# A change to a kernel

A Trainium2 kernel in raw Bass. Each change is traced through the code before it is run; then its result is given, and at the end why.

## The inputs

From the reference program:

~~~python
D_MODEL = 1024
BATCH = 1
SEQ = 128
DEPTH = 2
DEC_BATCH = 1
DEC_SEQ = 512
PAST_LEN = 128
GRID_W = 64
EPS = 1e-6
ROPE_THETA = 10000.0
ROPE_DIM = 32
Q_BLOCK = 128
F32 = jnp.float32
H_A = 4
DK_A = ROPE_DIM
DV_A = 2 * DK_A
W_A = H_A * DV_A
H_B = 8
NOPE_B = 64
ROPE_B = ROPE_DIM
DV_B = 64
W_B = H_B * DV_B
Q_RANK_B = 256
KV_RANK_B = 128
H_C = 4
DK_C = 64
DV_C = 64
W_QK_C = H_C * DK_C
W_C = H_C * DV_C
CONV_C = 3
CHUNK_C = 64
MIX_W = W_A + W_B + W_C
A_Q = 0
A_K = A_Q + H_A * 2 * DK_A
A_V = A_K + H_A * 2 * DK_A
B_QC = A_V + W_A
B_KVC = B_QC + Q_RANK_B
B_KR = B_KVC + KV_RANK_B
C_QKV = B_KR + ROPE_B
C_G = C_QKV + 2 * W_QK_C + W_C
C_BF = C_G + W_C
C_BB = C_BF + H_C
C_AF = C_BB + H_C
C_AB = C_AF + H_C
P_IN = C_AB + H_C
PEER_HEADS = 8
N_KEYS = 128
N_EXPERTS = N_KEYS * N_KEYS
PEER_TOPK = 16
PEER_DQ = 256
PEER_BLOCK = 128
kernel_name = 'hybrid_diffusion_prefix_step'
~~~

The reference program's inputs, by name, type and shape:

~~~text
x_prompt: float32 [1, 128, 1024]
x_sample: float32 [1, 512, 1024]
cache_a_k: float32 [1, 2, 128, 4, 2, 32]
cache_a_v: float32 [1, 2, 128, 4, 64]
cache_b_ckv: float32 [1, 2, 128, 128]
cache_b_krope: float32 [1, 2, 128, 32]
state_c_fwd: float32 [1, 2, 4, 64, 64]
state_c_bwd: float32 [1, 2, 4, 64, 64]
c: float32 [1, 1024]
c_ctx: float32 [1024]
w_mod: float32 [2, 1024, 6144]
b_mod: float32 [2, 6144]
g_norm1: float32 [2, 1024]
w_in: float32 [2, 1024, 2224]
lam_q1: float32 [2, 32]
lam_k1: float32 [2, 32]
lam_q2: float32 [2, 32]
lam_k2: float32 [2, 32]
g_subln: float32 [2, 64]
g_qc: float32 [2, 256]
w_uq: float32 [2, 256, 768]
g_kvc: float32 [2, 128]
w_ukv: float32 [2, 128, 1024]
conv_c: float32 [2, 3, 768]
a_log_f: float32 [2, 4]
a_log_b: float32 [2, 4]
dt_bias_f: float32 [2, 4]
dt_bias_b: float32 [2, 4]
g_onorm: float32 [2, 64]
w_out: float32 [2, 1024, 1024]
g_norm2: float32 [2, 1024]
w_pq: float32 [2, 1024, 2048]
peer_keys: float32 [2, 8, 2, 128, 128]
peer_u: float32 [2, 16384, 1024]
peer_v: float32 [2, 16384, 1024]
g_final: float32 [1024]
~~~

## The kernel

This version passes the check below. Parts that the changes do not touch are left out, as marked.

~~~python
import math
from contextlib import ExitStack
import numpy as np
import concourse.bass as bass
from concourse import mybir
F32 = mybir.dt.float32
U32 = mybir.dt.uint32
ALU = mybir.AluOpType
ACT = mybir.ActivationFunctionType
AX = mybir.AxisListType
P = 128
D, L = 1024, 2
LAYERS = L
KT = D // P
NT = 5
TOK = NT * P
EPS = 1e-6
QA, KA, VA, QC, KVC, KR, GATE, BF, TM = 0, 256, 512, 768, 1024, 1152, 1184, 1440, 1456
TM_CHUNKS = [(0, 512), (512, 1024), (1024, TM)]
FM_CHUNKS = [(0, 512), (512, 768)]
MOD_CHUNKS = 12
WCH = 512
LINE = 644
HA, HB, HC = 4, 8, 4
KEYS = 6 * P
NH, NK, TOPK = 8, 128, 16
SLOTS = NH * TOPK
RING = 8
R_SUB, R_QC, R_KVC, R_ON, R_LAM, R_ALOG, R_DT, R_LI, R_OFF, R_END = 0, 64, 320, 448, 512, 640, 648, 656, 658, 659
V_BMOD, V_G1, V_G2, V_CONV, V_END = 0, 48, 56, 64, 82
NEG = -3.0e38
def kcol(t):
    return 0 if t == 0 else P * (t + 1)
class Chain:
    def __init__(self, eng, sem):
        self.eng, self.sem, self.n = eng, sem, 0
    def mark(self, ins):
        self.n += 1
        ins.then_inc(self.sem, 1)
        return self.n
    def wait(self, n):
        self.eng.wait_ge(self.sem, n)
    def link(self, ins):
        self.wait(self.mark(ins))
# ... lines 45 to 49 left out
    def sem(self, name):
        if name not in self.sems:
            self.sems[name] = self.nc.alloc_semaphore(name)
        return self.sems[name]
    def sb(self, ctx, name, shape, dt=F32):
        return ctx.enter_context(self.nc.sbuf_tensor(name, shape, dt))
def bc(ap, axis, n):
    a = ap.unsqueeze(axis)
    shape = list(a.shape)
    shape[axis] = n
    return a.to_broadcast(shape)
def start(p):
    nc, d, sem = p.nc, p.d, p.sem
    with nc.Block() as block:
        @block.sync
        def _(sp):
            sp.dma_start(p.cons[:, :], d["consts"]).then_inc(sem("load_const"), 16)
            sp.dma_start(p.rope[:, :, :, :], d["rope"]).then_inc(sem("load_const"), 16)
            sp.dma_start(p.sc[:, :, :], d["cond"]).then_inc(sem("load_cond"), 16)
            sp.dma_start(p.x[:, 0, :], d["xp"]).then_inc(sem("load_const"), 16)
            sp.dma_start(p.x[:, 1:NT, :], d["xs"]).then_inc(sem("load_const"), 16)
            sp.wait_ge(sem("load_const"), 64)
        @block.scalar
        def _(act):
            act.wait_ge(sem("load_cond"), 16)
            nc.scalar.activation(p.sc[:, :, :], p.sc[:, :, :], ACT.Silu).then_inc(sem("silu_c"), 1)
            act.wait_ge(sem("silu_c"), 1)
def mod_and_project(p, lay):
    nc, d, sem = p.nc, p.d, p.sem
    ps = p.ps
# ... lines 80 to 90 left out
    def w_arrived(pe, c):
        pe.wait_ge(wsem[c % 3], 16 * (c // 3 + 1))
    with nc.Block() as block:
        @block.sync
        def _(sp):
            sp.dma_start(p.vec[:, :], d["vecs"][bass.ds(lay, 1)].rearrange("a p n -> p (a n)")).then_inc(sem("load_vec"), 16)
            sp.dma_start(p.row[:, :], d["rows"][bass.ds(lay, 1)].to_broadcast([P, R_END])).then_inc(sem("load_row"), 16)
            for c in range(n_chunks):
                if c >= MOD_CHUNKS + 3:
                    sp.wait_ge(sem("proj"), jobs_until[c - 3])
                elif c >= 3:
                    sp.wait_ge(sem("w_used"), c - 2)
                if c < MOD_CHUNKS:
                    src = d["w_mod"][bass.ds(lay, 1), :, :, c * WCH:(c + 1) * WCH]
                    w = WCH
                elif c < MOD_CHUNKS + len(TM_CHUNKS):
                    a, b = TM_CHUNKS[c - MOD_CHUNKS]
                    src = d["w_in_tm"][bass.ds(lay, 1), :, :, a:b]
                    w = b - a
                else:
                    a, b = FM_CHUNKS[c - MOD_CHUNKS - len(TM_CHUNKS)]
                    src = d["w_in_fm"][bass.ds(lay, 1), :, :, a:b]
                    w = b - a
                sp.dma_start(p.wring[:, c % 3, :, 0:w], src.rearrange("a p k n -> p (a k) n")).then_inc(wsem[c % 3], 16)
        @block.scalar
        def _(act):
            for t in range(NT):
                if t >= 1:
                    act.wait_ge(sem("square1"), t)
                nc.scalar.activation(p.junk[:, :], p.x[:, t, :], ACT.Square,
                                     accum_out=p.ss1[:, t:t + 1]).then_inc(sem("square1"), 1)
            act.wait_ge(sem("square1"), NT)
            nc.scalar.activation(p.rt1[:, 0:NT], p.ss1[:, 0:NT], ACT.Sqrt, bias=p.eps[:, 0:1],
                                 scale=1.0 / D).then_inc(sem("root1"), 1)
            for j, (kind, c, i, a, b) in enumerate(jobs):
                if j % 2 == 0:
                    act.wait_ge(sem("proj"), j + 1)
                    dst, src = proj_evac(p, j, kind, i, a, b)
                    nc.scalar.activation(dst, src, ACT.Copy).then_inc(sem("proj_out_act"), 1)
        @block.vector
        def _(dve):
            own = Chain(dve, sem("dve_mod"))
# ... lines 133 to 142 stand in the diff
                                                    in1=bc(p.vec[:, V_G1:V_G1 + 8], 2, 2), op0=ALU.add, op1=ALU.mult))
            own.link(nc.vector.scalar_tensor_tensor(out=p.A2[:, :, :], in0=p.mod[:, 32:40, :], scalar=1.0,
                                                    in1=bc(p.vec[:, V_G2:V_G2 + 8], 2, 2), op0=ALU.add, op1=ALU.mult))
            def scaled(t):
                if t >= 2:
                    dve.wait_ge(sem("turned1"), t - 1)
                nc.vector.tensor_scalar(p.xn[:, t % 2, :], p.x[:, t, :], p.rt1[:, t:t + 1], None,
                                        ALU.mult).then_inc(sem("scaled1"), 1)
            scaled(0)
            for t in range(NT):
# ... lines 153 to 156 left out
                for k in range(KT):
                    nc.vector.tensor_scalar(p.hT[:, k, t * P:(t + 1) * P],
                                            ps[1 + 2 * (t % 2) + k // 4][:, (k % 4) * P:(k % 4 + 1) * P],
                                            p.A1[:, k, g:g + 1], p.mod[:, k, g:g + 1],
                                            ALU.mult, ALU.add).then_inc(sem("h_ready"), 1)
            for j, (kind, c, i, a, b) in enumerate(jobs):
                if j % 2 == 1:
                    dve.wait_ge(sem("proj"), j + 1)
                    dst, src = proj_evac(p, j, kind, i, a, b)
# ... lines 166 to 179 stand in the diff
                    pe.wait_ge(sem("h_ready"), KT * (t - 1))
                for k in range(KT):
                    last = nc.tensor.transpose(ps[1 + 2 * (t % 2) + k // 4][:, (k % 4) * P:(k % 4 + 1) * P],
                                               p.xn[:, t % 2, k * P:(k + 1) * P], p.ident)
                last.then_inc(sem("turned1"), 1)
            chunk = -1
            for j, (kind, c, i, a, b) in enumerate(jobs):
                if c != chunk:
                    w_arrived(pe, c)
                    chunk = c
                if j == 0:
                    pe.wait_ge(sem("h_ready"), KT * NT)
# ... lines 192 to 194 left out
                for k in range(KT):
                    if kind == "tm":
                        last = nc.tensor.matmul(bank[:, 0:b - a], p.hT[:, k, i * P:(i + 1) * P],
                                                p.wring[:, c % 3, k, 0:b - a], start=(k == 0), stop=(k == KT - 1))
                    else:
                        lo, hi = (0, P) if i == 0 else (P, TOK)
                        last = nc.tensor.matmul(bank[:, 0:hi - lo], p.wring[:, c % 3, k, b * P:(b + 1) * P],
                                                p.hT[:, k, lo:hi], start=(k == 0), stop=(k == KT - 1))
# ... lines 203 to 210 left out
def conv(p):
    nc, sem, ps = p.nc, p.sem, p.ps
    with nc.Block() as block:
        @block.vector
        def _(dve):
            own = Chain(dve, sem("dve_conv"))
            for pair in range(3):
                for tap in range(3):
                    for b in (2 * pair, 2 * pair + 1):
                        w = p.vec[:, V_CONV + 3 * b + tap:V_CONV + 3 * b + tap + 1]
                        x = p.qkvT[:, b, tap:tap + LINE - 2]
                        if tap == 0:
                            n = own.mark(nc.vector.tensor_scalar(p.convd[:, b, :], x, w, None, ALU.mult))
                        else:
                            own.wait(6 * pair + 2 * tap - 1 + b % 2)
                            n = own.mark(nc.vector.scalar_tensor_tensor(
                                out=p.convd[:, b, :], in0=x, scalar=w, in1=p.convd[:, b, :],
                                op0=ALU.mult, op1=ALU.add))
        @block.scalar
        def _(act):
            for b in range(6):
                act.wait_ge(sem("dve_conv"), 6 * (b // 2) + 5 + b % 2)
                nc.scalar.activation(p.convd[:, b, :], p.convd[:, b, :], ACT.Silu).then_inc(sem("conv_silu"), 1)
            nc.scalar.activation(p.proj[:, :, GATE:BF], p.proj[:, :, GATE:BF], ACT.Silu).then_inc(sem("gate_silu"), 1)
            act.wait_ge(sem("gate_silu"), 1)
            for t in range(NT):
                for h, (a, b) in enumerate(((0, 512), (512, 768))):
                    act.wait_ge(sem("conv_turned"), 2 * t + h + 1)
                    nc.scalar.activation(p.qkv[:, t, a:b], ps[(2 * t + h) % 8][:, 0:b - a],
                                         ACT.Copy).then_inc(sem("qkv_out"), 1)
        @block.tensor
        def _(pe):
            for t in range(NT):
                lo = 0 if t == 0 else 130 + P * (t - 1)
                for h, (a, b) in enumerate(((0, 4), (4, 6))):
                    j = 2 * t + h
                    pe.wait_ge(sem("conv_silu"), b)
                    if j >= 8:
                        pe.wait_ge(sem("qkv_out"), j - 7)
                    for k in range(a, b):
                        last = nc.tensor.transpose(ps[j % 8][:, (k - a) * P:(k - a + 1) * P],
                                                   p.convd[:, k, lo:lo + P], p.ident)
                    last.then_inc(sem("conv_turned"), 1)
def delta(p, lay):
    nc, sem, ps = p.nc, p.sem, p.ps
    steps = [(0, 0)] + [(t, NT - t) for t in range(1, NT)]
# ... lines 257 to 261 left out
    with nc.Block() as block:
        @block.sync
        def _(sp):
            sp.wait_ge(sem("states_zero"), 1)
            sp.wait_ge(sem("step0"), 1)
            sp.wait_ge(sem("step1"), 1)
            for d, name in enumerate(("sf", "sb")):
                sp.dma_start(p.d["out_" + name][bass.ds(lay, 1)].rearrange("l h d v -> d (l h) v"),
                             p.state[:, d, :, :]).then_inc(sem("store"), 16)
            sp.wait_ge(sem("store"), 32)
            for d, name in enumerate(("sf", "sb")):
                sp.dma_start(p.state[:, d, :, :],
                             p.d["in_" + name][bass.ds(lay, 1)].rearrange("l h d v -> d (l h) v")).then_inc(sem("load_state"), 16)
        @block.gpsimd
        def _(pool):
            nc.gpsimd.memset(p.state[:, :, :, :], 0.0).then_inc(sem("states_zero"), 1)
            for s in range(NT):
                for lvl in range(7):
                    for d in range(2):
                        pool.wait_ge(sem(f"lt_ready{d}"), s + 1)
                        n = 7 * s + lvl
                        if n >= 2:
                            pool.wait_ge(sem(f"t1{d}"), n - 1)
                        nc.gpsimd.tensor_tensor(p.mlt[:, d, lvl_buf(n), :, :], p.lt[:, d, :, :],
                                                bc(p.lmask[:, d, lvl, :], 1, HC), ALU.mult).then_inc(sem(f"mlt{d}"), 1)
        @block.scalar
        def _(act):
# ... lines 289 to 324 left out
            nc.scalar.activation(p.sso[:, :, :], p.sso[:, :, :], ACT.Sqrt, bias=p.eps[:, 0:1],
                                 scale=1.0 / 64).then_inc(sem("root_o"), 1)
        @block.vector
        def _(dve):
# ... lines 329 to 425 left out
        def _(pe):
# ... lines 427 to 434 left out
            for s in range(NT):
                for d in range(2):
                    t = tile_of(s, d)
                    B = ps[4 * d:4 * d + 4]
# ... lines 439 to 442 left out
                    for h in range(HC):
                        mm = nc.tensor.transpose(B[3][0:64, h * P:(h + 1) * P], p.qkv[:, t, 64 * h:64 * h + 64], p.ident)
# ... lines 445 to 448 left out
                    for h in range(HC):
                        mm = nc.tensor.matmul(B[1][:, h * P:(h + 1) * P], p.bet[:, t, 4 * d + h:4 * d + h + 1].to_broadcast([P, P]),
                                              p.ident, start=True, stop=True)
                    mm.then_inc(sem(f"rows{d}"), 1)
                for d in range(2):
                    B = ps[4 * d:4 * d + 4]
# ... lines 455 to 458 left out
                    for h in range(HC):
                        mm = nc.tensor.matmul(B[3][:, h * P:(h + 1) * P], p.kT[:, d, h * P:(h + 1) * P],
                                              p.qT[:, d, h * P:(h + 1) * P], start=True, stop=True)
                    mm.then_inc(sem(f"kk{d}"), 1)
                for lvl in range(7):
                    for d in range(2):
                        B = ps[4 * d:4 * d + 4]
# ... lines 466 to 475 left out
                    for d in range(2):
                        B = ps[4 * d:4 * d + 4]
# ... lines 478 to 487 left out
                for d in range(2):
                    B = ps[4 * d:4 * d + 4]
# ... lines 490 to 498 left out
                for d in range(2):
                    B = ps[4 * d:4 * d + 4]
# ... lines 501 to 506 left out
                for d in range(2):
                    B = ps[4 * d:4 * d + 4]
# ... lines 509 to 520 left out
    nc, d, sem, ps = p.nc, p.d, p.sem, p.ps
# ... lines 522 to 525 left out
        for half in range(2):
# ... lines 527 to 543 left out
    at = {job: j for j, job in enumerate(jobs)}
# ... lines 545 to 562 left out
        def _(pool):
            nc.gpsimd.memset(p.krp[:, :, 0:64], 0.0).then_inc(sem("pads"), 1)
            nc.gpsimd.memset(p.ckr[:, 0:64], 0.0).then_inc(sem("pads"), 1)
# ... lines 566 to 678 left out
def attend(p):
    nc, sem, ps = p.nc, p.sem, p.ps
# ... lines 681 to 697 left out
    A, B = 32.0 ** -0.5, 96.0 ** -0.5
    with nc.Block() as block:
        @block.tensor
        def _(pe):
# ... lines 702 to 720 left out
            def turn(o):
# ... lines 722 to 726 left out
                src = p.prob[:, (n - 1) % 4, :]
# ... lines 728 to 749 left out
        def _(act):
# ... lines 751 to 762 left out
            for m in range(len(maps) + 4):
                if m < len(maps):
# ... lines 765 to 771 left out
                    sc = p.score2(s, nk)
                    nc.scalar.activation(p.prob[:, m % 4, 0:nk], sc, ACT.Exp, bias=p.nmax[:, m % 4:m % 4 + 1],
                                         scale=B if i is None else A, accum_out=p.esum[:, m % 4:m % 4 + 1]).then_inc(sem("a_exp"), 1)
# ... lines 775 to 777 left out
            nc.scalar.activation(p.ssa[:, :, :], p.ssa[:, :, :], ACT.Sqrt, bias=p.eps[:, 0:1],
                                 scale=1.0 / 64).then_inc(sem("root_a"), 1)
        @block.vector
        def _(dve):
# ... lines 782 to 794 left out
            def weigh(o):
# ... lines 796 to 841 left out
def project_out(p, lay):
    nc, d, sem, ps = p.nc, p.d, p.sem, p.ps
# ... lines 844 to 847 left out
    with nc.Block() as block:
        @block.sync
        def _(sp):
            load_weights_out(p, sp, lay, range(0, 2))
        @block.tensor
        def _(pe):
# ... lines 854 to 884 left out
        def _(act):
# ... lines 886 to 893 left out
            for t in range(NT):
# ... lines 895 to 897 left out
                nc.scalar.activation(p.rt1[:, t:t + 1], p.ss1[:, t:t + 1], ACT.Sqrt, bias=p.eps[:, 0:1], scale=1.0 / D).then_inc(sem("root2"), 1)
            for t in range(NT):
                act.wait_ge(sem("h2_turned"), t + 1)
                for h in range(2):
                    nc.scalar.activation(p.h2T[:, 4 * h:4 * h + 4, t * P:(t + 1) * P],
                                         ps[h].rearrange("p (k n) -> p k n", k=4), ACT.Copy).then_inc(sem("h2T_out"), 1)
        @block.vector
        def _(dve):
            own = Chain(dve, sem("dve_out"))
            for u, (v, g, half) in enumerate(units):
                if u >= 2:
                    dve.wait_ge(sem("row_mm"), u - 1)
                nc.vector.tensor_tensor(p.diag4[:, u % 2, :].rearrange("p (k n) -> p k n", k=4), bc(p.ident, 1, 4),
                                        bc(vecs[v][:, 4 * half:4 * half + 4, g], 2, P), ALU.mult).then_inc(sem("diag2"), 1)
            dve.wait_ge(sem("row_out"), len(units))
            def norm(t):
# ... lines 914 to 918 left out
                nc.vector.tensor_tensor(p.mixed[:, t, :], p.mixed[:, t, :], p.rows[:, 2, g, :], ALU.add).then_inc(sem("h2_ready"), 1)
            for t in range(NT):
                g = 0 if t == 0 else 1
                for c in range(2):
                    j = 2 * t + c
                    cols = slice(c * 512, c * 512 + 512)
                    dve.wait_ge(sem("wout_mm"), j + 1)
                    own.link(nc.vector.tensor_tensor(p.gated[:, cols], ps[4 + j % 4], p.rows[:, 0, g, cols], ALU.mult))
                    nc.vector.tensor_tensor(p.x[:, t, cols], p.x[:, t, cols], p.gated[:, cols], ALU.add).then_inc(sem("res1"), 1)
# ... lines 928 to 930 left out
def load_weights_out(p, sp, lay, chunks):
    for c in chunks:
# ... lines 933 to 937 left out
        src = p.d["w_out"] if c < 2 else p.d["w_pq"]
        a = WCH * (c if c < 2 else c - 2)
        sp.dma_start(p.wring2[:, c % 2, :, :], src[bass.ds(lay, 1), :, :, a:a + WCH].rearrange("l p k n -> p (l k) n")).then_inc(p.sem(f"load_v{c % 2}"), 16)
def route(p, lay):
    nc, d, sem, ps = p.nc, p.d, p.sem, p.ps
    C = 4
# ... lines 944 to 949 left out
    at = {job: j for j, job in enumerate(jobs)}
    with nc.Block() as block:
        @block.sync
        def _(sp):
            sp.dma_start(p.keysT[:, :], d["keysT"][bass.ds(lay, 1)].rearrange("l p n -> p (l n)")).then_inc(sem("load_keys"), 16)
            load_weights_out(p, sp, lay, range(2, 6))
        @block.tensor
        def _(pe):
            for j, (kind, c, i, g) in enumerate(jobs):
                if j >= 8:
                    pe.wait_ge(sem("r_out"), j - 7)
                b = ps[j % 8]
                if kind == "q":
                    if (i, g) == (0, 0):
                        pe.wait_ge(sem(f"load_v{c % 2}"), 16 * (2 + c // 2))
                    lo, hi = (0, P) if g == 0 else (P, TOK)
                    for k in range(KT):
                        last = nc.tensor.matmul(b[:, 0:hi - lo], p.wring2[:, c % 2, k, i * P:(i + 1) * P], p.h2T[:, k, lo:hi],
                                                start=(k == 0), stop=(k == KT - 1))
                    last.then_inc(sem("pq_mm"), 1)
                else:
                    if i == 0:
                        pe.wait_ge(sem("load_keys"), 16)
                        pe.wait_ge(sem("r_out"), at[("q", c, 3, 1)] + 1)
# ... lines 974 to 978 left out
        def _(act):
            for j, (kind, c, i, g) in enumerate(jobs):
                b = ps[j % 8]
                if kind == "q":
                    act.wait_ge(sem("pq_mm"), 8 * c + 2 * i + g + 1)
                    if c >= 2 and (i, g) == (0, 0):
                        act.wait_ge(sem("sc_mm"), NT * (c - 1))
                    lo, hi = (0, P) if g == 0 else (P, TOK)
                    nc.scalar.activation(p.qpT[:, c % 2, i, lo:hi], b[:, 0:hi - lo], ACT.Copy).then_inc(sem("r_out"), 1)
# ... lines 988 to 1047 stand in the diff
            free = pool.alloc_register("rows_free")
            pool.reg_mov(free, 1)
            staged = pool.alloc_register("halves_staged")
            pool.reg_mov(staged, 1)
# ... lines 1052 to 1063 stand in the diff
                        if s > 0:
                            row_is_free()
# ... lines 1066 to 1140 stand in the diff
        @block.scalar
        def _(act):
            for t in range(NT):
                if t >= 1:
                    act.wait_ge(sem("square_f"), t)
                nc.scalar.activation(p.junk[:, :], p.x[:, t, :], ACT.Square, accum_out=p.ss1[:, t:t + 1]).then_inc(sem("square_f"), 1)
            act.wait_ge(sem("square_f"), NT)
            nc.scalar.activation(p.rt1[:, 0:NT], p.ss1[:, 0:NT], ACT.Sqrt, bias=p.eps[:, 0:1], scale=1.0 / D).then_inc(sem("root_f"), 1)
        @block.vector
        def _(dve):
            dve.wait_ge(sem("root_f"), 1)
            nc.vector.reciprocal(p.rt1[:, 0:NT], p.rt1[:, 0:NT]).then_inc(sem("recip_f"), 1)
            dve.wait_ge(sem("recip_f"), 1)
            dve.wait_ge(sem("load_gf"), 16)
            for t in range(NT):
                nc.vector.scalar_tensor_tensor(out=p.x[:, t, :], in0=p.x[:, t, :], scalar=p.rt1[:, t:t + 1], in1=p.tmp[:, :],
                                               op0=ALU.mult, op1=ALU.mult).then_inc(sem("y_ready"), 1)
        @block.sync
        def _(sp):
            sp.dma_start(p.tmp[:, :], d["g_final"].to_broadcast([P, D])).then_inc(sem("load_gf"), 16)
            sp.wait_ge(sem("y_ready"), 1)
            sp.dma_start(d["yp"], p.x[:, 0, :]).then_inc(sem("store_y"), 16)
            sp.wait_ge(sem("y_ready"), NT)
            sp.dma_start(d["ys"], p.x[:, 1:NT, :]).then_inc(sem("store_y"), 16)
            sp.wait_ge(sem("store_y"), 32)
def build(nc, dram, stop=None, dumps=None):
    p = Prog(nc, dram)
    with ExitStack() as ctx:
        p.psall = ctx.enter_context(nc.psum_tensor("psall", [P, 8 * 512], F32))
        p.ps = [p.psall[:, 512 * i:512 * i + 512] for i in range(8)]
        p.score2 = lambda s, nk: p.psall[:, 512 * s:512 * s + nk]
        sb = p.sb
        p.x = sb(ctx, "x", [P, NT, D])
        p.cons = sb(ctx, "cons", [P, CONS])
        p.rope = sb(ctx, "rope", [P, 2, 4, 32])
        p.sc = sb(ctx, "sc", [P, KT, 2])
        p.vec = sb(ctx, "vec", [P, V_END])
        p.row = sb(ctx, "row", [P, R_END])
# ... lines 1179 to 1184 left out
        p.ident = p.cons[:, 0:P]
# ... lines 1186 to 1188 left out
        p.io16 = p.cons[:, 18 * P:18 * P + 16]
# ... lines 1190 to 1199 left out
        if stop is None:
            p.tmp = sb(ctx, "tmp", [P, D])
            finish(p)
def layer(p, lay, stop, dumps):
    nc, sb = p.nc, p.sb
    def at(name):
        if stop != name:
            return False
        for n, ap in dumps(p).items():
            nc.sync.dma_start(p.d[n], ap).then_inc(p.sem("dump"), 16)
            nc.sync.wait_ge(p.sem("dump"), 16 * (1 + list(dumps(p)).index(n)))
        return True
    with ExitStack() as whole:
        p.mixed = sb(whole, "mixed", [P, NT, D])
        with ExitStack() as c1:
            p.proj = sb(c1, "proj", [P, NT, TM])
            with ExitStack() as c2:
                p.qkv = sb(c2, "qkv", [P, NT, 768])
                with ExitStack() as c3:
                    p.qkvT = sb(c3, "qkvT", [P, 6, LINE])
# ... lines 1220 to 1225 stand in the diff
                            return
                    with ExitStack() as c4:
                        p.convd = sb(c4, "convd", [P, 6, LINE - 2])
                        conv(p)
                        if at("conv"):
                            return
                with ExitStack() as c3:
# ... lines 1233 to 1249 left out
                    p.X = sb(c3, "X", [P, 2, HC, P])
# ... lines 1251 to 1266 left out
            with ExitStack() as c2:
# ... lines 1268 to 1274 left out
                with ExitStack() as c3:
# ... lines 1276 to 1289 left out
                    prepare_attention(p, lay)
                with ExitStack() as c3:
# ... lines 1292 to 1297 left out
                    p.r01 = sb(c3, "r01", [P, 2])
                    p.ssa = sb(c3, "ssa", [P, NT, 4])
                    p.gsub = sb(c3, "gsub", [P, 64])
                    attend(p)
                    if at("attend"):
                        return
        p.gt2 = sb(whole, "gt2", [P, 2, D])
# ... lines 1305 to 1312 stand in the diff
                p.diag4 = sb(c2, "diag4", [P, 2, 512])
                p.gated = sb(c2, "gated", [P, D])
# ... lines 1315 to 1347 stand in the diff
    i = np.arange(P)
    c = np.zeros((P, CONS), np.float32)
    c[:, 0:P] = np.eye(P)
    c[:, P:2 * P] = 1.0
    upper = (i[:, None] <= i[None, :]).astype(np.float32)
    c[:, 2 * P:3 * P] = upper
    c[:, 3 * P:4 * P] = upper.T
# ... lines 1355 to 1372 left out
def lay_out(i):
# ... lines 1374 to 1386 left out
    rows = np.concatenate([f["g_subln"], f["g_qc"], f["g_kvc"], f["g_onorm"]] + lam
# ... lines 1388 to 1390 left out
    cons, rope = constants()
# ... lines 1392 to 1424 left out
~~~

## The check

Each version is built for the chip and then run in the instruction-level simulator with its race detector on. The run must end, and the outputs must be finite and agree with the reference within bounds. A version can fail by a data race, a semaphore race, a deadlock, NaN or inf, wrong values, a read of memory that it has not written, or a refusal by the build. The simulator fills memory that was never written with NaN and refuses most reads of bytes that still belong to an earlier tile. The race detector takes semaphore waits and drains, with what follows from them, as order. Queue order serves between TensorE's matmuls and transposes, except in the row-tile case below; on another engine it does not order a compute instruction's write after an earlier compute instruction's read, whatever the distance. It also counts as data races, when nothing orders them, two engines on one PSUM bank and 32-partition quadrant, reads included; two matmuls from different row tiles of one tiling mode into one bank and quadrant; and two Pool instructions in which different Q7 cores both read or both write the same 16 partitions, the cores being counted from each operand's start partition. A wait on an engine's compute instruction covers its earlier compute instructions. Most reads of SBUF or PSUM bytes last written under another tensor's name are refused, padding included.

## Change 1, to the kernel above

~~~diff
--- before.py
+++ after.py
@@ -133,10 +133,15 @@
             nc.vector.memset(p.qkvT[:, :, 0:1], 0.0)
             nc.vector.memset(p.qkvT[:, :, 129:131], 0.0)
             nc.vector.memset(p.qkvT[:, :, LINE - 1:LINE], 0.0)
+            for c in range(MOD_CHUNKS):
+                dve.wait_ge(sem("w_used"), c + 1)
+                if c >= 2:
+                    dve.wait_ge(sem("mod_turned"), c - 1)
+                nc.vector.tensor_copy(p.mrow[0:2, c % 2, :], ps[5 + c % 2][0:2, :]).then_inc(sem("mod_row"), 1)
             dve.wait_ge(sem("root1"), 1)
             own.link(nc.vector.reciprocal(p.rt1[:, 0:NT], p.rt1[:, 0:NT]))
             dve.wait_ge(sem("load_vec"), 16)
-            dve.wait_ge(sem("w_used"), MOD_CHUNKS)
+            dve.wait_ge(sem("mod_turned"), MOD_CHUNKS)
             own.link(nc.vector.tensor_tensor(p.mod[:, :, :], ps[0][:, 0:96].rearrange("p (n g) -> p n g", g=2),
                                              bc(p.vec[:, V_BMOD:V_BMOD + 48], 2, 2), ALU.add))
             own.mark(nc.vector.scalar_tensor_tensor(out=p.A1[:, :, :], in0=p.mod[:, 8:16, :], scalar=1.0,
@@ -166,14 +171,22 @@
                     nc.vector.tensor_copy(dst, src).then_inc(sem("proj_out_dve"), 1)
         @block.tensor
         def _(pe):
-            for c in range(MOD_CHUNKS):
-                w_arrived(pe, c)
-                for b in range(4):
-                    col = 2 * (4 * c + b)
+            for c in range(MOD_CHUNKS + 1):
+                if c < MOD_CHUNKS:
+                    w_arrived(pe, c)
+                    if c >= 2:
+                        pe.wait_ge(sem("mod_row"), c - 1)
                     for k in range(KT):
-                        last = nc.tensor.matmul(ps[0][:, col:col + 2], p.wring[:, c % 3, k, b * P:(b + 1) * P],
-                                                p.sc[:, k, :], start=(k == 0), stop=(k == KT - 1))
-                last.then_inc(sem("w_used"), 1)
+                        last = nc.tensor.matmul(ps[5 + c % 2][0:2, :], p.sc[:, k, :], p.wring[:, c % 3, k, :],
+                                                start=(k == 0), stop=(k == KT - 1))
+                    last.then_inc(sem("w_used"), 1)
+                if c >= 1:
+                    pe.wait_ge(sem("mod_row"), c)
+                    for b in range(4):
+                        col = 2 * (4 * (c - 1) + b)
+                        last = nc.tensor.transpose(ps[0][:, col:col + 2], p.mrow[0:2, (c - 1) % 2, b * P:(b + 1) * P],
+                                                   p.ident[0:2, 0:2])
+                    last.then_inc(sem("mod_turned"), 1)
             for t in range(NT):
                 pe.wait_ge(sem("scaled1"), t + 1)
                 if t >= 2:
@@ -988,60 +1001,71 @@
                 else:
                     act.wait_ge(sem("sc_mm"), NT * c + i + 1)
                     nc.scalar.activation(p.sub[:, i, 512 * c:512 * c + 512], b, ACT.Copy).then_inc(sem("r_out"), 1)
-            for t in range(NT):
-                act.wait_ge(sem("centred"), t + 1)
-                nc.scalar.activation(p.gat[:, t, :], p.gat[:, t, :], ACT.Exp).then_inc(sem("gate_exp"), 1)
-        @block.vector
-        def _(dve):
-            own = Chain(dve, sem("dve_route"))
-            def top16(src, n, val, idx):
-                for half in range(2):
-                    lo, hi = 8 * half, 8 * half + 8
-                    for r in range(n):
-                        m = own.mark(nc.vector.max(val(r)[:, lo:hi], src(r)))
-                    own.wait(m)
-                    for r in range(n):
-                        own.mark(nc.vector.max_index(idx(r)[:, lo:hi], val(r)[:, lo:hi], src(r)))
-                    if half == 0:
-                        for r in range(n):
-                            m = own.mark(nc.vector.match_replace(src(r), val(r)[:, lo:hi], src(r), NEG))
-                    own.wait(own.n)
-            for t in range(NT):
-                dve.wait_ge(sem("r_out"), at[("s", C - 1, t, 0)] + 1)
-                top16(lambda r: p.sub[:, t, r * P:(r + 1) * P], 16, lambda r: p.tv[:, r, :], lambda r: p.ti[:, r, :])
-                own.link(nc.vector.tensor_copy(p.tf[:, :, :], p.ti[:, :, :]))
-                cand = p.sub[:, t, :].rearrange("p (h i j) -> p h i j", h=NH, i=TOPK)
-                tv = p.tv[:, :, :].rearrange("p (h s) k -> p h s k", s=2)
-                tf = p.tf[:, :, :].rearrange("p (h s) k -> p h s k", s=2)
-                own.link(nc.vector.tensor_tensor(cand, bc(tv[:, :, 0, :], 3, TOPK), bc(tv[:, :, 1, :], 2, TOPK), ALU.add))
-                top16(lambda r: p.sub[:, t, r * 256:(r + 1) * 256], NH, lambda r: p.bv[:, r, :], lambda r: p.bi[:, r, :])
-                own.mark(nc.vector.tensor_scalar(p.bij[:, 0, :, :], p.bi[:, :, :], 4, None, ALU.logical_shift_right))
-                own.link(nc.vector.tensor_scalar(p.bij[:, 1, :, :], p.bi[:, :, :], 15, None, ALU.bitwise_and))
-                own.link(nc.vector.tensor_copy(p.bf[:, :, :, :], p.bij[:, :, :, :]))
-                pick = cand
-                for s in range(2):
-                    own.link(nc.vector.tensor_tensor(pick, bc(p.bf[:, s, :, :], 3, TOPK), p.io16.unsqueeze(1).unsqueeze(1).to_broadcast([P, NH, TOPK, TOPK]), ALU.is_equal))
-                    own.link(nc.vector.tensor_tensor(pick, pick, bc(tf[:, :, s, :], 2, TOPK), ALU.mult))
-                    own.link(nc.vector.tensor_reduce(p.ex[:, s, :, :], pick, AX.X, ALU.add))
-                own.link(nc.vector.scalar_tensor_tensor(out=p.ex[:, 0, :, :], in0=p.ex[:, 0, :, :], scalar=128.0, in1=p.ex[:, 1, :, :],
-                                                        op0=ALU.mult, op1=ALU.add))
-                own.mark(nc.vector.tensor_scalar(p.eidx[:, t, :], p.ex[:, 0, :, :].rearrange("p h k -> p (h k)"),
-                                                 p.row[:, R_OFF:R_OFF + 1], None, ALU.add))
-                gat = p.gat[:, t, :].rearrange("p (h k) -> p h k", h=NH)
-                nc.vector.tensor_tensor(gat, p.bv[:, :, :], p.bv[:, :, 0:1].to_broadcast([P, NH, TOPK]), ALU.subtract).then_inc(sem("centred"), 1)
-                dve.wait_ge(sem("gate_exp"), t + 1)
-                own.link(nc.vector.tensor_reduce(p.gs[:, :], gat, AX.X, ALU.add))
-                own.link(nc.vector.reciprocal(p.gs[:, :], p.gs[:, :]))
-                own.link(nc.vector.tensor_tensor(gat, gat, bc(p.gs[:, :], 2, TOPK), ALU.mult))
 def experts(p, lay):
     nc, d, sem, ps = p.nc, p.d, p.sem, p.ps
     H = RING
-    def tiles(eng, body):
-        with eng.Fori(0, NH) as h:
-            body(0, 0, h, h)
-        with eng.Fori(1, NT) as t:
-            with eng.Fori(0, NH) as h:
-                body(t, 1, h, t * NH + h)
+    a, b = (0, 1)
+    def tile(ap, t):
+        return ap[:, t, :] if type(t) is int else ap[:, bass.ds(t, 1), :].rearrange("p a n -> p (a n)")
+    def route_piece(dve, steps, i, t, h):
+        v = nc.vector
+        row = [p.r_sub[:, 0:NK], p.r_sub[:, NK:2 * NK]]
+        def step():
+            dve.wait_ge(sem("piece"), steps)
+            dve.reg_add(steps, steps, 1)
+        def mark(ins):
+            ins.then_inc(sem("piece"), 1)
+        step()
+        if i == 0:
+            mark(v.tensor_copy(p.r_sub[:, :], tile(p.sub, t)[:, bass.ds(h * 2 * NK, 2 * NK)]))
+        elif i in (1, 3):
+            c = slice(0, 8) if i == 1 else slice(8, 16)
+            v.max(p.r_top[:, a, c], row[a])
+            mark(v.max(p.r_top[:, b, c], row[b]))
+        elif i in (2, 4):
+            c = slice(0, 8) if i == 2 else slice(8, 16)
+            v.max_index(p.r_ix[:, a, c], p.r_top[:, a, c], row[a])
+            mark(v.max_index(p.r_ix[:, b, c], p.r_top[:, b, c], row[b]))
+            if i == 2:
+                step()
+                v.match_replace(row[a], p.r_top[:, a, c], row[a], NEG)
+                mark(v.match_replace(row[b], p.r_top[:, b, c], row[b], NEG))
+        elif i == 5:
+            v.tensor_tensor(p.r_cand[:, :].rearrange("p (i j) -> p i j", i=TOPK), bc(p.r_top[:, a, :], 2, TOPK),
+                            bc(p.r_top[:, b, :], 1, TOPK), ALU.add)
+            mark(v.tensor_copy(p.r_ixf[:, :, :], p.r_ix[:, :, :]))
+        elif i in (6, 9):
+            c = slice(0, 8) if i == 6 else slice(8, 16)
+            mark(v.max(p.r_best[:, c], p.r_cand[:, :]))
+        elif i in (7, 10):
+            c = slice(0, 8) if i == 7 else slice(8, 16)
+            mark(v.max_index(p.r_pos[:, c], p.r_best[:, c], p.r_cand[:, :]))
+        elif i == 8:
+            mark(v.match_replace(p.r_cand[:, :], p.r_best[:, 0:8], p.r_cand[:, :], NEG))
+        elif i == 11:
+            v.tensor_scalar(p.r_ij[:, a, :], p.r_pos[:, :], 4, None, ALU.logical_shift_right)
+            mark(v.tensor_scalar(p.r_ij[:, b, :], p.r_pos[:, :], 15, None, ALU.bitwise_and))
+        elif i == 12:
+            v.tensor_tensor(p.r_gate[:, :], p.r_best[:, :], p.r_best[:, 0:1].to_broadcast([P, TOPK]),
+                            ALU.subtract).then_inc(sem("centred"), 1)
+            mark(v.tensor_copy(p.r_ijf[:, :, :], p.r_ij[:, :, :]))
+        elif i == 13:
+            v.tensor_tensor(p.r_pick[:, a, :, :], bc(p.r_ijf[:, a, :], 2, TOPK), bc(p.io16, 1, TOPK), ALU.is_equal)
+            mark(v.tensor_tensor(p.r_pick[:, b, :, :], bc(p.r_ijf[:, b, :], 2, TOPK), bc(p.io16, 1, TOPK), ALU.is_equal))
+        elif i == 14:
+            mark(v.tensor_tensor(p.r_pick[:, :, :, :], p.r_pick[:, :, :, :], bc(p.r_ixf[:, :, :], 2, TOPK), ALU.mult))
+        else:
+            mark(v.tensor_reduce(p.r_ex[:, :, :], p.r_pick[:, :, :, :], AX.X, ALU.add))
+            dve.wait_ge(sem("gate_exp"), t * NH + h + 1)
+            step()
+            v.reciprocal(p.r_gs[:, 0:1], p.r_gs[:, 1:2])
+            mark(v.scalar_tensor_tensor(out=p.r_e[:, :], in0=p.r_ex[:, a, :], scalar=float(NK), in1=p.r_ex[:, b, :],
+                                        op0=ALU.mult, op1=ALU.add))
+            step()
+            cols = bass.ds(h * TOPK, TOPK)
+            v.tensor_scalar(tile(p.eidx, t)[:, cols], p.r_e[:, :], p.row[:, R_OFF:R_OFF + 1], None,
+                            ALU.add).then_inc(sem("routed"), 1)
+            mark(v.tensor_scalar(tile(p.gat, t)[:, cols], p.r_gate[:, :], p.r_gs[:, 0:1], None, ALU.mult))
     with nc.Block() as block:
         @block.gpsimd
         def _(pool):
@@ -1052,12 +1076,12 @@
             def row_is_free():
                 pool.wait_ge(sem("row_free"), free)
                 pool.reg_add(free, free, 1)
-            def head(t, g, h, n):
+            def head(t, h, n):
                 for half in range(2):
                     row_is_free()
-                    cols = bass.ds(h * TOPK + half * H, H)
-                    e = p.eidx[:, t, cols] if g == 0 else p.eidx[:, bass.ds(t, 1), cols].rearrange("p a n -> p (a n)")
-                    nc.gpsimd.tensor_copy(p.stage[:, half, :], e).then_inc(sem("staged"), 1)
+                    if half == 0:
+                        pool.wait_ge(sem("routed"), n + 1)
+                    nc.gpsimd.tensor_copy(p.stage[:, half, :], tile(p.eidx, t)[:, bass.ds(h * TOPK + half * H, H)]).then_inc(sem("staged"), 1)
                     pool.wait_ge(sem("staged"), staged)
                     pool.reg_add(staged, staged, 1)
                     for s in range(H):
@@ -1066,75 +1090,96 @@
                         nc.gpsimd.indirect_dma_start(out=p.uv[:, s, :], out_offset=None, in_=d["peer_uv"],
                                                      in_offset=bass.IndirectOffsetOnAxis(ap=p.stage[:, half, s:s + 1], axis=0)
                                                      ).then_inc(sem(f"row_in{s}"), 16)
-            tiles(pool, head)
+            with pool.Fori(0, NT) as t:
+                with pool.Fori(0, NH) as h:
+                    head(t, h, t * NH + h)
         @block.vector
         def _(dve):
-            def begin(t, g):
-                src = p.mixed[:, t, :] if g == 0 else p.mixed[:, bass.ds(t, 1), :].rearrange("p a n -> p (a n)")
-                nc.vector.tensor_copy(p.hcur[:, :], src).then_inc(sem("h_here"), 1)
-                nc.vector.memset(p.y[:, :], 0.0).then_inc(sem("h_here"), 1)
-            def head(t, g, h, n):
-                dve.wait_ge(sem("h_here"), 2 * t + 2)
-                for half in range(2):
-                    for s in range(H):
-                        dve.wait_ge(sem(f"row_in{s}"), (lay * NT * NH + n) * 32 + (half + 1) * 16)
-                        nc.vector.tensor_tensor_reduce(out=p.uv[:, s, 0:D], in0=p.uv[:, s, 0:D], in1=p.hcur[:, :], scale=1.0, scalar=0.0,
-                                                       op0=ALU.mult, op1=ALU.add, accum_out=p.dot[:, half, s:s + 1]).then_inc(sem("dots"), 1)
-                    dve.wait_ge(sem("gelus"), 2 * n + half + 1)
-                    cols = bass.ds(h * TOPK + half * H, H)
-                    gat = p.gat[:, t, cols] if g == 0 else p.gat[:, bass.ds(t, 1), cols].rearrange("p a n -> p (a n)")
-                    nc.vector.tensor_tensor(p.wgt[:, half, :], p.act8[:, half, :], gat, ALU.mult).then_inc(sem("weights"), 1)
+            steps = dve.alloc_register("route_steps")
+            dve.reg_mov(steps, 1)
+            nc.vector.memset(p.r_gs[:, :], 0.0).then_inc(sem("piece"), 1)
+            with dve.Fori(0, NH) as h:
+                for i in range(16):
+                    route_piece(dve, steps, i, 0, h)
+            def tile_pass(t, more):
+                g = 0 if type(t) is int and t == 0 else 1
+                nc.vector.tensor_copy(p.hcur[:, :], tile(p.mixed, t)).then_inc(sem("h_here"), 1)
+                with dve.Fori(0, NH) as h:
+                    n = t * NH + h
+                    rows = dve.snap((lay * NT * NH + n) * 32)
+                    dve.wait_ge(sem("h_here"), t + 1)
+                    for s in range(TOPK):
+                        dve.wait_ge(sem(f"row_in{s % H}"), rows + (s // H + 1) * 16)
+                        nc.vector.tensor_tensor_reduce(out=p.uv[:, s % H, 0:D], in0=p.uv[:, s % H, 0:D], in1=p.hcur[:, :], scale=1.0,
+                                                       scalar=0.0, op0=ALU.mult, op1=ALU.add, accum_out=p.dot[:, s:s + 1]).then_inc(sem("dots"), 1)
+                        if more:
+                            route_piece(dve, steps, s, t + 1, h)
+                        if s % 2 == 1 and s >= 3:
+                            weigh(t, h, n, s // 2 - 1)
+                    weigh(t, h, n, NH - 1)
                 for c in range(2):
                     cols = slice(c * 512, c * 512 + 512)
-                    dve.wait_ge(sem("head_sum"), n + 1)
-                    nc.vector.tensor_tensor(p.y[:, cols], p.y[:, cols], ps[c], ALU.add).then_inc(sem("y_added"), 1)
-                dve.wait_ge(sem("y_added"), 2 * n + 2)
-            def end(t, g):
-                nc.vector.tensor_tensor(p.y[:, :], p.y[:, :], p.gt2[:, g, :], ALU.mult).then_inc(sem("residual"), 1)
-                dve.wait_ge(sem("residual"), 2 * t + 1)
-                x = p.x[:, t, :] if g == 0 else p.x[:, bass.ds(t, 1), :].rearrange("p a n -> p (a n)")
-                nc.vector.tensor_tensor(x, x, p.y[:, :], ALU.add).then_inc(sem("residual"), 1)
-                dve.wait_ge(sem("residual"), 2 * t + 2)
-            begin(0, 0)
-            with dve.Fori(0, NH) as h:
-                head(0, 0, h, h)
-            end(0, 0)
-            with dve.Fori(1, NT) as t:
-                begin(t, 1)
-                with dve.Fori(0, NH) as h:
-                    head(t, 1, h, t * NH + h)
-                end(t, 1)
+                    dve.wait_ge(sem("tile_sum"), t + 1)
+                    nc.vector.tensor_tensor(p.y[:, cols], ps[c], p.gt2[:, g, cols], ALU.mult).then_inc(sem("y_read"), 1)
+                dve.wait_ge(sem("y_read"), 2 * t + 2)
+                nc.vector.tensor_tensor(tile(p.x, t), tile(p.x, t), p.y[:, :], ALU.add).then_inc(sem("residual"), 1)
+                dve.wait_ge(sem("residual"), t + 1)
+                dve.reg_add(passes, passes, 1)
+            def weigh(t, h, n, q):
+                dve.wait_ge(sem("gelus"), n * NH + q + 1)
+                nc.vector.tensor_tensor(p.wgt[:, 2 * q:2 * q + 2], p.act16[:, 2 * q:2 * q + 2],
+                                        tile(p.gat, t)[:, bass.ds(h * TOPK + 2 * q, 2)], ALU.mult).then_inc(sem("weights"), 1)
+            passes = dve.alloc_register("passes")
+            dve.reg_mov(passes, 0)
+            tile_pass(0, True)
+            with dve.Fori(1, NT - 1) as t:
+                tile_pass(t, True)
+            tile_pass(NT - 1, False)
         @block.scalar
         def _(act):
-            def head(t, g, h, n):
-                for half in range(2):
-                    act.wait_ge(sem("dots"), n * TOPK + (half + 1) * H)
-                    nc.scalar.activation(p.act8[:, half, :], p.dot[:, half, :], ACT.Gelu_apprx_tanh).then_inc(sem("gelus"), 1)
-                    act.wait_ge(sem("weights"), 2 * n + half + 1)
-                    for s in range(H):
-                        act.wait_ge(sem("row_free"), n * TOPK + half * H + s + 1)
-                        nc.scalar.activation(p.diag[:, s, :], p.ident, ACT.Copy, scale=p.wgt[:, half, s:s + 1]).then_inc(sem("diags"), 1)
-            tiles(act, head)
+            nc.scalar.activation(p.zero[:, :], p.ident, ACT.Copy, scale=0.0).then_inc(sem("zeros"), 1)
+            def gates(n):
+                act.wait_ge(sem("centred"), n + 1)
+                nc.scalar.activation(p.r_gate[:, :], p.r_gate[:, :], ACT.Exp, accum_out=p.r_gs[:, 1:2]).then_inc(sem("gate_exp"), 1)
+            with act.Fori(0, NH) as h:
+                gates(h)
+            def head(n, more):
+                for q in range(NH + 1):
+                    if q < NH:
+                        act.wait_ge(sem("dots"), n * TOPK + 2 * q + 2)
+                        nc.scalar.activation(p.act16[:, 2 * q:2 * q + 2], p.dot[:, 2 * q:2 * q + 2], ACT.Gelu_apprx_tanh).then_inc(sem("gelus"), 1)
+                    if q >= 1:
+                        act.wait_ge(sem("weights"), n * NH + q)
+                        for s in (2 * q - 2, 2 * q - 1):
+                            act.wait_ge(sem("row_free"), n * TOPK + s + 1)
+                            nc.scalar.activation(p.diag[:, s % H, :], p.ident, ACT.Copy, scale=p.wgt[:, s:s + 1]).then_inc(sem("diags"), 1)
+                    if more and q == 7:
+                        gates(n + NH)
+            with act.Fori(0, (NT - 1) * NH) as n:
+                head(n, True)
+            with act.Fori((NT - 1) * NH, NT * NH) as n:
+                head(n, False)
         @block.tensor
         def _(pe):
-            nc.tensor.matmul(ps[2][:, 0:8], p.ident, p.ident[:, 0:8], start=True, stop=True).then_inc(sem("row_free"), H)
-            def head(t, g, h, n):
-                for s in range(TOPK):
-                    pe.wait_ge(sem("diags"), n * TOPK + s + 1)
-                    if s == 0 and g == 1:
-                        pe.wait_ge(sem("y_added"), n * 2)
-                    for c in range(2):
-                        mm = nc.tensor.matmul(ps[c], p.diag[:, s % H, :], p.uv[:, s % H, D + 512 * c:D + 512 * c + 512],
-                                              start=(s == 0), stop=(s == TOPK - 1))
-                    if s < TOPK - 1:
+            def mark(inc):
+                nc.tensor.matmul(ps[2][:, 0:8], p.ident, p.ident[:, 0:8], start=True, stop=True).then_inc(sem("row_free"), inc)
+            mark(H)
+            with pe.Fori(0, NT) as t:
+                for c in range(2):
+                    pe.wait_ge(sem("zeros"), 1)
+                    nc.tensor.matmul(ps[c], p.zero[:, :], p.cons[:, 0:512], start=True, stop=False, skip_group_check=True)
+                with pe.Fori(0, NH) as h:
+                    for s in range(TOPK):
+                        pe.wait_ge(sem("diags"), (t * NH + h) * TOPK + s + 1)
+                        for c in range(2):
+                            mm = nc.tensor.matmul(ps[c], p.diag[:, s % H, :], p.uv[:, s % H, D + 512 * c:D + 512 * c + 512],
+                                                  start=False, stop=False, skip_group_check=True)
                         mm.then_inc(sem("row_free"), 1)
-                    else:
-                        mm.then_inc(sem("head_sum"), 1)
-                        pe.wait_ge(sem("head_sum"), n + 1)
-                        nc.tensor.matmul(ps[2][:, 0:8], p.ident, p.ident[:, 0:8], start=True, stop=True).then_inc(sem("row_free"), 1)
-                if g == 0:
-                    pe.wait_ge(sem("y_added"), n * 2 + 2)
-            tiles(pe, head)
+                for c in range(2):
+                    mm = nc.tensor.matmul(ps[c], p.zero[:, :], p.cons[:, 0:512], start=False, stop=True, skip_group_check=True)
+                mm.then_inc(sem("tile_sum"), 1)
+                pe.wait_ge(sem("y_read"), 2 * t + 2)
+                nc.tensor.matmul(ps[2][:, 0:8], p.ident, p.ident[:, 0:8], start=True, stop=True)
 def finish(p):
     nc, d, sem = p.nc, p.d, p.sem
     with nc.Block() as block:
@@ -1220,6 +1265,7 @@
                     with ExitStack() as c4:
                         p.hT = sb(c4, "hT", [P, KT, TOK])
                         p.xn = sb(c4, "xn", [P, 2, D])
+                        p.mrow = sb(c4, "mrow", [2, 2, WCH])
                         p.wring = sb(c4, "wring", [P, 3, KT, WCH])
                         mod_and_project(p, lay)
                         if at("project"):
@@ -1305,8 +1351,10 @@
         p.gat = sb(whole, "gat", [P, NT, SLOTS])
         p.eidx = sb(whole, "eidx", [P, NT, SLOTS], U32)
         with ExitStack() as c1:
-            p.h2T = sb(c1, "h2T", [P, KT, TOK])
-            p.wring2 = sb(c1, "wring2", [P, 2, KT, WCH])
+            region = sb(c1, "region", [P, RING * 2 * D])
+            p.h2T = region[:, 0:KT * TOK].rearrange("p (k n) -> p k n", k=KT)
+            p.wring2 = region[:, KT * TOK:KT * TOK + 2 * KT * WCH].rearrange("p (b k n) -> p b k n", b=2, k=KT)
+            p.uv = region[:, :].rearrange("p (s n) -> p s n", s=RING)
             with ExitStack() as c2:
                 p.mixedT = sb(c2, "mixedT", [P, KT, TOK])
                 p.rows = sb(c2, "rows", [P, 3, 2, D])
@@ -1315,33 +1363,35 @@
                 project_out(p, lay)
                 if at("out"):
                     return
+            p.sub = sb(c1, "sub", [P, NT, 2048])
             with ExitStack() as c2:
                 p.qpT = sb(c2, "qpT", [P, 2, 4, TOK])
                 p.keysT = sb(c2, "keysT", [P, 16 * P])
-                p.sub = sb(c2, "sub", [P, NT, 2048])
-                p.tv = sb(c2, "tv", [P, 16, TOPK])
-                p.tf = sb(c2, "tf", [P, 16, TOPK])
-                p.bv = sb(c2, "bv", [P, NH, TOPK])
-                p.bf = sb(c2, "bf", [P, 2, NH, TOPK])
-                p.ex = sb(c2, "ex", [P, 2, NH, TOPK])
-                p.gs = sb(c2, "gs", [P, NH])
-                p.ti = sb(c2, "ti", [P, 16, TOPK], U32)
-                p.bi = sb(c2, "bi", [P, NH, TOPK], U32)
-                p.bij = sb(c2, "bij", [P, 2, NH, TOPK], U32)
                 route(p, lay)
-                if at("route"):
-                    return
-        with ExitStack() as c1:
-            p.uv = sb(c1, "uv", [P, RING, 2 * D])
             p.hcur = sb(c1, "hcur", [P, D])
             p.y = sb(c1, "y", [P, D])
-            p.dot = sb(c1, "dot", [P, 2, RING])
-            p.act8 = sb(c1, "act8", [P, 2, RING])
-            p.wgt = sb(c1, "wgt", [P, 2, RING])
             p.diag = sb(c1, "diag", [P, RING, P])
+            p.zero = sb(c1, "zero", [P, P])
+            p.dot = sb(c1, "dot", [P, TOPK])
+            p.act16 = sb(c1, "act16", [P, TOPK])
+            p.wgt = sb(c1, "wgt", [P, TOPK])
             p.stage = sb(c1, "stage", [P, 2, RING], U32)
+            p.r_sub = sb(c1, "r_sub", [P, 2 * NK])
+            p.r_top = sb(c1, "r_top", [P, 2, TOPK])
+            p.r_ix = sb(c1, "r_ix", [P, 2, TOPK], U32)
+            p.r_ixf = sb(c1, "r_ixf", [P, 2, TOPK])
+            p.r_cand = sb(c1, "r_cand", [P, TOPK * TOPK])
+            p.r_best = sb(c1, "r_best", [P, TOPK])
+            p.r_pos = sb(c1, "r_pos", [P, TOPK], U32)
+            p.r_ij = sb(c1, "r_ij", [P, 2, TOPK], U32)
+            p.r_ijf = sb(c1, "r_ijf", [P, 2, TOPK])
+            p.r_gate = sb(c1, "r_gate", [P, TOPK])
+            p.r_gs = sb(c1, "r_gs", [P, 2])
+            p.r_pick = sb(c1, "r_pick", [P, 2, TOPK, TOPK])
+            p.r_ex = sb(c1, "r_ex", [P, 2, TOPK])
+            p.r_e = sb(c1, "r_e", [P, TOPK])
             experts(p, lay)
-            if at("experts"):
+            if at("route") or at("experts"):
                 return
 CONS = 18 * P + 18
 def constants():
~~~

### Trace

Step 1. The hunks in order.
- DVE, `mod_and_project`: twelve copies of `ps[5 + c % 2][0:2, :]` into `p.mrow`, raising `mod_row`; the later wait moves from `w_used` to `mod_turned`.
- PE, same function: `p.sc` becomes stationary (2 columns) and `wring` moving (512), into banks 5 and 6; the transposes go to bank 0 and raise `mod_turned`.
- `route`: the gate Exp and the whole DVE block go.
- `experts`: adds `route_piece` with semaphores `piece`, `centred`, `gate_exp` and `routed`.
- Pool: `head` waits for `routed`, and the loops cover all tiles.
- DVE, `experts`: `tile_pass` and `weigh`. ACT: `gates` and a 9-trip `q` loop. PE: whole-tile accumulation in `ps[0]` and `ps[1]`, with `tile_sum` and `y_read`.
- Allocation: `mrow`; `region` with views `h2T`, `wring2` and `uv`; `sub` lives longer; the `r_*` tiles.

Step 2. Mod hunks: can banks 5 and 6 or `mrow` be overwritten early? PE at c=2 waits `mod_row` >= 1, so copy 0 has left bank 5. DVE copy 2 waits `mod_turned` >= 1, so the transposes of chunk 0 have read slot 0. At c=12, PE only transposes chunk 11 after `mod_row` >= 12; DVE copy 11 needs `w_used` 12 and `mod_turned` 10, both raised earlier. Neither side blocks. The transpose takes [2,128] with a 2x2 identity and gives [128,2], which fits `ps[0][:, col:col+2]`; column 2(4(c-1)+b) matches the old layout. A matmul of 512 fp32 columns fills one bank, which is legal.

Step 3. Is `wring` refilled early? SP waits `w_used` >= c-2 for chunk c, and `w_used` now rises after the row matmuls, the only readers of the slot. That holds. DVE reads bank 0 after `mod_turned` 12, so no PE write is left there.

Step 4. Region: h2T has 8*640 = 5120 floats, wring2 8192, total 13312 of 16384. All three views have one tensor name, and the gathers rewrite each `uv` row before DVE reads it. Space in route: the printed globals come to 33820 B, mixed, gt2, gat and eidx to 33792, region 65536, sub 40960, qpT 20480, keysT 8192. That is 202780 B against about 212992 usable. Lines 1179 to 1184 are left out, so the total cannot be formed; the same sum for the old version is 197692, a growth of 5088 B. The printed part leaves about 10,000 B.

Step 5. `route_piece` counting: the memset gives `piece`=1 and `steps` starts at 1. Each `step()` is paired with one `mark`, piece 2 having two and piece 15 three. Unmarked companions (`v.max` on row a, for example) precede a marked instruction, whose wait covers them. `r_sub` is rewritten at piece 0 after piece 4's mark, and `r_gate` at piece 12 after the previous head's last mark. ACT overwrites `r_gs[:, 1:2]` only after `centred`, which follows the previous reciprocal. No unordered pair is seen here.

Step 6. Prelude for tile 0: DVE's piece 12 raises `centred` to h+1; ACT in `act.Fori(0, NH)` runs `gates(h)` and raises `gate_exp` to h+1; DVE piece 15 waits `t * NH + h + 1` = h+1. After eight trips `gate_exp` = 8 and `centred` = 8. This ends.

Step 7. `tile_pass(0, True)`, h=0, n=0. Question: do the new waits of DVE and ACT interlock? DVE's order per s is: dot, `route_piece(dve, steps, s, t + 1, h)`, then for odd s >= 3 `weigh(t, h, n, s // 2 - 1)`. Weights:
- s=3 gives weigh 0, `weights`=1;
- s=5 gives 2, s=7 gives 3, s=9 gives 4, s=11 gives 5;
- s=13 gives weigh 5, `weights`=6;
- s=15 gives weigh 6, `weights`=7, but only after `route_piece` 15;
- weigh 7 follows the s loop.

Step 8. ACT in `head(0, True)`: q=0 waits `dots` 2 and does its gelu. q=1 waits `dots` 4, then `weights` 1, which s=3 supplies. q=6 waits `dots` 14, then `weights` 6, supplied at s=13. At q=7 it waits `dots` 16, met by the dot at s=15, raises `gelus` to 8, then executes `act.wait_ge(sem("weights"), n * NH + q)`, a wait for 7. Only afterwards in that trip comes `if more and q == 7: gates(n + NH)`.

Step 9. DVE at s=15: after the dot, piece 15 performs the reduce and then `dve.wait_ge(sem("gate_exp"), t * NH + h + 1)` with t=1, h=0, a wait for 9. `gate_exp` is 8 from the prelude. The ninth increment belongs to `gates(8)`, behind ACT's wait for `weights` 7. The seventh `weights` increment belongs to weigh 6, behind DVE's wait for `gate_exp` 9. Could another instruction supply either? `gate_exp` is raised only in `gates`, `weights` only in `weigh`. Both are ordered streams with blocking waits, so the cycle is closed.

Step 10. Is s=15 reached? The second half needs slots refilled: PE's initial `mark(H)` gives `row_free` 8, then matmul s=0 follows diag 0 after `weights` 1, and frees slot 0 for s=8. For s=15, slot 7 must be free: matmul 7 needs diag 7, made at q=4 with `weights` 4, given at s=9. Pool's `routed` >= 1 was raised in the prelude. So s=15 is reached.

Step 11. The remaining places: PE zeroes banks 0 and 1 after `zeros`, DVE reads after `tile_sum`, and the next tile waits `y_read` 2t+2; these orders hold. The left-out clearing of semaphores between layers cannot matter, since the stall is in the first layer's first head.

Step 12. Ranking: no printed line shows an earlier race or illegal operand; the unprinted space total is a lesser risk. The DVE/ACT cycle between `gate_exp` 9 and `weights` 7 is met on every schedule at n=0. The forecast is that the run stops in a deadlock.

Verdict before the run: it deadlocks (chance of passing: 3 in 100).

### Result

The version deadlocked.

~~~text
DeadlockException: Deadlock detected!
simulate(): machine quiescent with 13 timeline(s) still parked — deadlock:
  Core 0: DVE waits for ACT, ACT waits for DVE.
  The program has branches, so an instruction said to be still to come may never run.
  Core 0: DVE is stuck at I-8040 (EventSemaphore, just before kernel.py:1061): gate_exp (Sem239) is 8 and must be >= 9. ACT I-8529 (Activation, kernel.py:1143) adds 1 on each pass of its loop, and ACT is stuck in that loop at I-8631; 1 more instruction would add to it.
  Core 0: ACT is stuck at I-8631 (RegisterAlu, just before kernel.py:1155): weights (Sem243) is 6 and must be >= 7. DVE I-7913 (TensorTensor, kernel.py:1130) adds 1 on each pass of its loop, and DVE is stuck in that loop at I-8040; 23 more instructions would add to it.
  Core 0: PL is stuck at I-7681 (RegisterAlu, just before kernel.py:1090): row_free (Sem226) is 20 and must be >= 21. PE I-8768 (Matmult, kernel.py:1165) adds 8 on each pass of its loop, and PE is stuck in that loop at I-8852; 16 more instructions would add to it.
  Core 0: PE is stuck at I-8852 (Matmult, kernel.py:1175): diags (Sem248) is 12 and must be >= 13. ACT I-8555 (Activation, kernel.py:1155) adds 1 on each pass of its loop, and ACT is stuck in that loop at I-8631; 31 more instructions would add to it.
  Core 0: SP is stuck at I-8892 (EventSemaphore, just before kernel.py:1243): barrier_Pool_Activation_PE_DVE_SP_release (Sem97) is 0 and mu
~~~

## Trying a fix

Steps 8 and 9 found this fault: DVE parks with `gate_exp` at 8 of 9, ACT with `weights` at 6 of 7. Pool, at `row_free` 20, and PE, at `diags` 12, wait downstream. At `q == 7`, `gates(n + NH)` must precede the wait for `weights`.

~~~diff
--- before.py
+++ after.py
@@ -1149,4 +1149,6 @@
                         act.wait_ge(sem("dots"), n * TOPK + 2 * q + 2)
                         nc.scalar.activation(p.act16[:, 2 * q:2 * q + 2], p.dot[:, 2 * q:2 * q + 2], ACT.Gelu_apprx_tanh).then_inc(sem("gelus"), 1)
+                    if more and q == 7:
+                        gates(n + NH)
                     if q >= 1:
                         act.wait_ge(sem("weights"), n * NH + q)
@@ -1154,6 +1156,4 @@
                             act.wait_ge(sem("row_free"), n * TOPK + s + 1)
                             nc.scalar.activation(p.diag[:, s % H, :], p.ident, ACT.Copy, scale=p.wgt[:, s:s + 1]).then_inc(sem("diags"), 1)
-                    if more and q == 7:
-                        gates(n + NH)
             with act.Fori(0, (NT - 1) * NH) as n:
                 head(n, True)
~~~

At `q == 7` ACT now needs only `dots` 16 and `centred` n + NH + 1, raised by DVE at s=15 and s=12, both before piece 15 waits. `gate_exp` 9 then releases DVE, whose weigh 6 gives `weights` 7. No count or space changes. The last tile runs no pieces, and its `weigh` reads are covered by the `y_read` wait. The residual risk is a hidden fault later in the layer, or in left-out semaphore clearing. Chance of passing: 83 in 100.

The patched version passed the check.

The run confirms that the patch cures the fault: the check ends with correct outputs, though the patched version was not run on a chip. No wait is added; `gates` moves ahead of one trip's `weights` wait, so the diags of that trip follow the Exp. Routing stays interleaved. The try's "must precede" is too strong: by the printed code, running weigh 6 before piece 15 on DVE would also give `weights` 7 before the `gate_exp` wait, though that order was not run. The prelude's `gates(h)` has no `weights` wait before it, so no other printed place needs mending. The pass does not prove each hunk alone.

## Why change 1 failed

The deciding rule comes from the code: each engine meets its blocking waits in program order, and no other engine increments either semaphore. Before the change the gate Exp ran in `route`, where ACT met no `weights` wait. The same waits would hang a chip, since the Trainium skill's page "Debugging Trainium Hangs" lists an unsatisfiable set of semaphore waits as a cause of hangs. A chip was not run.

The trace in hindsight. The forecast was right, and by the real cause; steps 7 to 9 decided it. Step 10's claim that s=15 is reached is confirmed, because DVE stopped at the `gate_exp` wait. The byte counts of step 4 and the pairing of waits and marks in step 5 hold on a recount. Step 4 could not form the full space total because lines are left out, and step 11 set aside the unseen clearing of semaphores. The build settles the space doubt, and the patched version's pass bears out the orders that steps 2, 3, 5 and 11 found to hold, as far as the checker goes.

To carry over. When side work with its own waits is interleaved into a loop that engines share, write out each engine's waits and increments in program order, and check that the increment a side wait needs does not sit behind a wait whose own needed increment comes after that side wait, directly or through other engines.
